# A change to a kernel

A Trainium2 kernel in raw Bass. Each change is traced through the code before it is run; then its result is given, and at the end why.

## The inputs

From the reference program:

~~~python
D_MODEL = 1024
BATCH = 1
SEQ = 256
DEPTH = 2
ATT_HEADS = 8
ATT_HEAD_DIM = 64
ATT_V_DIM = 2 * ATT_HEAD_DIM
ROPE_DIM = ATT_HEAD_DIM // 4
ROPE_THETA = 500000.0
Q_BLOCK = 128
SSM_INNER = 2 * D_MODEL
SSM_HEAD_DIM = 64
SSM_HEADS = SSM_INNER // SSM_HEAD_DIM
SSM_GROUPS = 8
SSM_STATE = 128
SSM_CONV = 5
SSM_CHUNK = 128
DT_MIN = 0.001
DT_MAX = 0.1
PEER_HEADS = 8
PEER_KEYS = 128
PEER_EXPERTS = PEER_KEYS * PEER_KEYS
PEER_KEY_DIM = 256
PEER_HALF = PEER_KEY_DIM // 2
PEER_TOPK = 16
PEER_BLOCK = 128
RMS_EPS = 1e-6
Q_COLS = ATT_HEADS * 2 * ATT_HEAD_DIM
K_COLS = ATT_HEADS * 2 * ATT_HEAD_DIM
V_COLS = ATT_HEADS * ATT_V_DIM
Z_COLS = SSM_INNER
XBC_COLS = SSM_INNER + 2 * SSM_GROUPS * SSM_STATE
DT_COLS = 2 * SSM_HEADS
GATE_COLS = 2 * D_MODEL
IN_COLS = Q_COLS + K_COLS + V_COLS + Z_COLS + XBC_COLS + DT_COLS + GATE_COLS
kernel_name = "hybrid_diffattn_ssd_peer_encoder"
~~~

The reference program's inputs, by name, type and shape:

~~~text
x: float32 [1, 256, 1024]
positions: int32 [1, 256]
norm1_g: float32 [2, 1024]
w_in: float32 [2, 1024, 11328]
gate_b: float32 [2, 2048]
diff_lam: float32 [2, 4, 64]
subln_g: float32 [2, 128]
w_att_br: float32 [2, 1024, 1024]
conv_w: float32 [2, 5, 4096]
conv_b: float32 [2, 4096]
dt_bias: float32 [2, 2, 32]
a_log: float32 [2, 2, 32]
d_skip: float32 [2, 32]
ssm_norm_g: float32 [2, 2048]
w_ssm_br: float32 [2, 2048, 1024]
w_out: float32 [2, 1024, 1024]
norm2_g: float32 [2, 1024]
peer_wq: float32 [2, 1024, 2048]
peer_keys: float32 [2, 8, 2, 128, 128]
peer_u: float32 [2, 16384, 1024]
peer_v: float32 [2, 16384, 1024]
final_g: float32 [1024]
~~~

## The kernel

This version passes the check below. Parts that the changes do not touch are left out, as marked.

~~~python
import math
from contextlib import ExitStack
import numpy as np
import concourse.bass as bass
from concourse import mybir
F32 = mybir.dt.float32
U32 = mybir.dt.uint32
I32 = mybir.dt.int32
ALU = mybir.AluOpType
ACT = mybir.ActivationFunctionType
AX = mybir.AxisListType
DEPTH, SEQ, DM = 2, 256, 1024
P = 128
TB = SEQ // P
KD = DM // P
HEADS, HD, VD = 8, 64, 128
ROPE = HD // 4
THETA = 500000.0
INNER, SH, SP_, GROUPS, STATE, CONV = 2048, 32, 64, 8, 128, 5
HPG = SH // GROUPS
XT = INNER // P
NXBC = (INNER + 2 * GROUPS * STATE) // P
PH, PK, TOPK = 8, 128, 16
EXPERTS = PK * PK
SLOTS = PH * TOPK
# ... lines 26 to 35 stand in the diff
    _at += _s
NPAR = _at
CONST_SIZES = [("ident", P), ("tri_le", P), ("tri_ge", P), ("ones", P), ("prot", P), ("iota", TOPK), ("freq", 1)]
CONST = {}
_at = 0
for _n, _s in CONST_SIZES:
    CONST[_n] = (_at, _at + _s)
    _at += _s
NCONST = _at
RING = 16
QUAD = 4
QUADS = RING // QUAD
WAVES = SLOTS // RING
# ... lines 49 to 51 left out
        self.sem, self.per_layer = sem, per_layer
    def at(self, layer, n):
        return layer * self.per_layer + n
# ... lines 55 to 60 left out
    def wait(self):
        self.eng.wait_ge(self.count.sem, self.count.at(self.layer, self.n))
def bc(ap, axis, n):
    shape = list(ap.shape)
    shape.insert(axis, n)
    return ap.unsqueeze(axis).broadcast_to(shape)
def encoder_kernel(nc, x, positions, consts, params, w_stream, w_dt, keys_t, norm2_rows, final_row,
                   peer_u, peer_v, out):
    with ExitStack() as ctx:
        base = [(nc.sbuf_base + 63) // 64 * 64]
        end = nc.sbuf_usable_end
        def place(at, name, shape, dt=F32):
            size = int(np.prod(shape[1:])) * 4
            assert at + size <= end, (name, at + size, end)
            return nc.alloc_sbuf_tensor_at(name, shape, dt, offset=at), (at + size + 31) // 32 * 32
# ... lines 76 to 78 left out
        x_tok = fixed("x_tok", [P, TB, DM])
        hT = fixed("hT", [P, KD, SEQ])
        w_ring = fixed("w_ring", [P, 2, 4096])
        cst = fixed("cst", [P, NCONST])
        cos_t = fixed("cos_t", [P, SEQ])
        sin_t = fixed("sin_t", [P, SEQ])
        par_all = fixed("par_all", [P, DEPTH, NPAR])
        par = fixed("par", [P, NPAR])
        wdt_all = fixed("wdt_all", [P, DEPTH, KD * 2 * SH])
# ... lines 88 to 100 left out
        def const(name):
            return cst[:, CONST[name][0]:CONST[name][1]]
        def param(name, i=0, n=None):
            a = PARAM[name][0] + i
            return par[:, a:(PARAM[name][1] if n is None else a + n)]
        ident, tri_le, tri_ge, ones = const("ident"), const("tri_le"), const("tri_ge"), const("ones")
        arena = base[0]
        at = arena
        xbc, at = place(at, "xbc", [P, NXBC, SEQ])
        qk, at = place(at, "qk", [P, 2 * HEADS, SEQ])
        x_fwd, _ = place(at - 2 * HEADS * SEQ * 4, "x_fwd", [P, TB, INNER])
        attT, _ = place(at, "attT", [P, KD, SEQ])
        x_bwd, _ = place(at, "x_bwd", [P, TB, INNER])
        v_tok, at = place(at + KD * SEQ * 4, "v_tok", [P, TB, DM])
        zT, at = place(at, "zT", [P, XT, SEQ])
        gateT, at = place(at, "gateT", [P, 2 * KD, SEQ])
        temps = at
        m_mat, at = place(at, "m_mat", [P, 2, 6, HPG, P])
        cbm, at = place(at, "cbm", [P, 2, 6, P])
        a_tri, at = place(at, "a_tri", [P, 4, HPG, P])
        y_grp, at = place(at, "y_grp", [P, 2, TB, HPG * SP_])
        dt_v, at = place(at, "dt_v", [P, TB, 2 * SH])
        a_v, at = place(at, "a_v", [P, TB, 2 * SH])
        f_col, at = place(at, "f_col", [P, TB, 2 * SH])
        off_b, at = place(at, "off_b", [P, 2 * SH])
        sp, at2 = place(temps + 16384, "sp", [P, 6, TB * 2 * SH])
        c_tmp, at2 = place(at2, "c_tmp", [P, 2, 2, SEQ])
        xn, _ = place(temps, "xn", [P, TB, DM])
        rot_tmp, at2 = place(at2, "rot_tmp", [P, 2, SEQ])
        e_buf, a3 = place(temps, "e_buf", [P, 2, 2, TB, SEQ])
        wT, a3 = place(a3, "wT", [P, 2, TB, SEQ])
        o_sq, a3 = place(temps, "o_sq", [P, TB * HEADS, VD])
        s_tmp, a3 = place(temps, "s_tmp", [P, 4, SEQ])
        y_sq2, _ = place(temps, "y_sq2", [P, 2, 2, SEQ])
        r_bc, _ = place(temps + 8192, "r_bc", [P, SEQ])
        trig, _ = place(temps, "trig", [P, 4, SEQ])
        pos_i, _ = place(temps + 8192, "pos_i", [P, SEQ], I32)
        o_view = a_tri[:].rearrange("p t r l -> p (t r l)").rearrange("p (b h e) -> p b h e", b=TB, h=HEADS)
        at = arena
        ring, at = place(at, "ring", [P, RING, DM])
# ... lines 141 to 152 stand in the diff
        ab_u, at = place(at, "ab_u", [P, 2, SLOTS], U32)
        ab_f, at = place(at, "ab_f", [P, 2, SLOTS])
        selv, at = place(at, "selv", [P, 2, SLOTS])
        ex_i, at = place(at, "ex_i", [P, TB, SLOTS], U32)
# ... lines 157 to 165 stand in the diff
        def two(b):
            return bank[b][:].rearrange("p (j t) -> p j t", j=2)
        def once(name):
            return ctx.enter_context(nc.semaphore(name))
        def sem(name, per_layer):
            return Count(once(name), per_layer)
        setup_loaded = once("setup_loaded")
        chunk_loaded = [sem(f"chunk_loaded{i}", 16 * CHUNKS // 2) for i in range(2)]
        chunk_begun = sem("chunk_begun", CHUNKS)
# ... lines 175 to 180 left out
        sq_done = sem("sq_done", 2)
# ... lines 182 to 184 left out
        bank_full = sem("bank_full", FILLS)
        bank_empty = sem("bank_empty", FILLS)
# ... lines 187 to 223 left out
        y_copied = sem("y_copied", GROUPS)
        y_turned = sem("y_turned", GROUPS)
        yz_ready = sem("yz_ready", GROUPS)
        ysq_ready = sem("ysq_ready", XT // 2)
        ysq_used = sem("ysq_used", XT // 2)
        yms_ready = sem("yms_ready", 1)
        yrms_ready = sem("yrms_ready", 1)
# ... lines 231 to 240 stand in the diff
        quad_free = sem("quad_free", QUADS * WAVES_LAYER)
        gelu_done = sem("gelu_done", TB)
        wgt_ready = sem("wgt_ready", TB)
        diag_ready = sem("diag_ready", TB * 3 * QUADS * WAVES)
        diag_used = sem("diag_used", 2 + TB * 3 * QUADS * WAVES)
        dve_step = sem("dve_step", DVE_STEPS)
        out_ready = once("out_ready")
# ... lines 248 to 252 left out
        def _(sync):
# ... lines 254 to 256 left out
            sync.dma_start(pos_i[:], positions.broadcast_to([P, SEQ])).then_inc(setup_loaded, 16)
            sync.dma_start(wdt_all[:], w_dt.rearrange("l p n -> p l n")).then_inc(setup_loaded, 16)
            for s in range(2):
                sync.dma_start(w_ring[:, s, :], w_stream[s]).then_inc(chunk_loaded[s].sem, 16)
            with sync.Fori(0, DEPTH * CHUNKS // 2 - 1) as i:
                for s in range(2):
                    sync.wait_ge(chunk_begun.sem, 2 * i + s + 2)
                    sync.dma_start(w_ring[:, s, :], w_stream[bass.ds(2 * i + s + 2, 1)].rearrange("a p n -> p (a n)"))\
                        .then_inc(chunk_loaded[s].sem, 16)
            sync.wait_ge(out_ready, 1)
            sync.dma_start(out[0].rearrange("(b p) d -> p b d", p=P), h2[:]).then_inc(stored, 16)
            sync.wait_ge(stored, 16)
        @block.tensor
        def _(pe):
            def wait(sig, n, L):
                pe.wait_ge(sig.sem, sig.at(L, n))
            def wait_alone(sig, value):
                value = pe.to_reg(value)
                pe.wait_ge(setup_loaded, 80)
                pe.wait_ge(sig.sem, value)
            pe.wait_ge(setup_loaded, 80)
            with pe.Fori(0, DEPTH) as L:
                def chunk_wait(c):
                    wait(chunk_loaded[c % 2], 16 * (c // 2 + 1), L)
                def turn_normed(u):
                    wait(xn_ready, u + 1, L)
                    for j in range(4):
                        for k in (2 * j, 2 * j + 1):
                            for b in range(TB):
                                ins = pe.transpose(two(j)[:, k % 2, b * P:(b + 1) * P],
                                                   xn[:, b, k * P:(k + 1) * P], ident)
                        ins.then_inc(bank_full.sem, 1)
                def project(slot, rhs, b0, full, ks=KD, tiles=4, free=lambda j: None):
                    w = w_ring[:, slot, :].rearrange("p (k n) -> p k n", k=ks)
                    for j in range(tiles):
                        if j % 2 == 0:
                            free(j // 2)
                        for k in range(ks):
                            ins = pe.matmul(two(b0 + j // 2)[:, j % 2, :], w[:, k, j * P:(j + 1) * P],
                                            rhs(k), start=(k == 0), stop=(k == ks - 1))
                            if j == 0 and k == 0:
                                ins.then_inc(chunk_begun.sem, 1)
                        if j % 2 == 1:
                            ins.then_inc(full.sem, 1)
                def half(c, u, m):
                    if u == 0:
                        chunk_wait(c)
                    wait(bank_empty, m - 1, L)
                    w = w_ring[:, c % 2, :].rearrange("p (k n) -> p k n", k=KD)
                    for j in (2 * u, 2 * u + 1):
                        for k in range(KD):
                            ins = pe.matmul(two(m % 2)[:, j % 2, :], w[:, k, j * P:(j + 1) * P], hT[:, k, :],
                                            start=(k == 0), stop=(k == KD - 1))
                            if j == 0 and k == 0:
                                ins.then_inc(chunk_begun.sem, 1)
                    ins.then_inc(bank_full.sem, 1)
                turn_normed(0)
                wait_alone(bank_empty, bank_empty.at(L, 4))
                with pe.Fori(0, 2) as i:
                    for s in range(2):
                        pe.wait_ge(chunk_loaded[s].sem, chunk_loaded[s].at(L, 16 * (i + 1)))
                        w = w_ring[:, s, :].rearrange("p (k n) -> p k n", k=KD)
                        for j in range(4):
                            m = 2 * s + j // 2
                            if j % 2 == 0:
                                pe.wait_ge(bank_empty.sem, bank_empty.at(L, M_QK + 4 * i + m - 1))
                            for k in range(KD):
                                ins = pe.matmul(two(m % 2)[:, j % 2, :], w[:, k, j * P:(j + 1) * P], hT[:, k, :],
                                                start=(k == 0), stop=(k == KD - 1))
                                if j == 0 and k == 0:
                                    ins.then_inc(chunk_begun.sem, 1)
                            if j % 2 == 1:
                                ins.then_inc(bank_full.sem, 1)
                for c in range(2):
                    for i in range(4 * c, 4 * c + 4):
                        wait(bank_empty, M_QK + i + 1, L)
# ... lines 333 to 336 left out
                    chunk_wait(C_V + c)
                    w = w_ring[:, c, :].rearrange("p (k n) -> p k n", k=KD)
                    for b in range(TB):
                        m = M_V + 2 * c + b
                        wait(bank_empty, m - 1, L)
                        for k in range(KD):
                            ins = pe.matmul(bank[m % 2][:], hT[:, k, b * P:(b + 1) * P], w[:, k, :],
                                            start=(k == 0), stop=(k == KD - 1))
                            if b == 0 and k == 0:
                                ins.then_inc(chunk_begun.sem, 1)
                        ins.then_inc(bank_full.sem, 1)
# ... lines 348 to 399 left out
                for j in range(4):
# ... lines 401 to 403 left out
                    ins.then_inc(bank_full.sem, 1)
                wait(bank_empty, M_ATT + 4, L)
                wait(cums_copied, 1, L)
                for c in range(2):
                    chunk_wait(C_ATT + c)
# ... lines 409 to 450 left out
                for g in range(GROUPS):
# ... lines 452 to 455 left out
                    if g < len(beside):
                        half(beside[g], 0, M_Z + 2 + 2 * g)
# ... lines 458 to 464 left out
                    for l in range(TB):
                        terms = [(0, 0, x_fwd), (2, 0, x_bwd), (5, 1, x_bwd)] if l == 0 else \
                                [(1, 1, x_fwd), (3, 1, x_bwd), (4, 0, x_fwd)]
                        for r in range(HPG):
                            h = HPG * g + r
                            col = l * HPG * SP_ + r * SP_
                            for n, (t, s, xs) in enumerate(terms):
                                ins = pe.matmul(bank[5 + p][:, col:col + SP_], m_mat[:, p, t, r, :],
                                                xs[:, s, h * SP_:(h + 1) * SP_], start=(n == 0), stop=(n == 2))
                    ins.then_inc(y_done.sem, 1)
                    if g < len(beside):
                        half(beside[g], 1, M_Z + 3 + 2 * g)
# ... lines 477 to 479 left out
                    for j in range(2):
                        for l in range(TB):
                            ins = pe.transpose(two(7)[:, j, l * P:(l + 1) * P], y_grp[:, p, l, j * P:(j + 1) * P], ident)
                    ins.then_inc(y_turned.sem, 1)
                for i in range(XT // 2):
                    wait(ysq_ready, i + 1, L)
                    for u in range(2):
                        ins = pe.matmul(bank[4][:, 0:SEQ], ones, y_sq2[:, i % 2, u, :],
# ... lines 488 to 490 left out
                wait(bank_empty, M_GSSM + 4, L)
                for c in range(4):
                    chunk_wait(C_SSM + c)
                    project(c % 2, lambda k: zT[:, k, :], c, mix_full, ks=XT, tiles=2)
                wait(mix_empty, 8, L)
                for c in range(2):
                    chunk_wait(C_OUT + c)
                    w = w_ring[:, c, :].rearrange("p (k n) -> p k n", k=KD)
                    for b in range(TB):
                        for k in range(KD):
                            ins = pe.matmul(bank[2 * c + b][:], gateT[:, k, b * P:(b + 1) * P], w[:, k, :],
                                            start=(k == 0), stop=(k == KD - 1))
                            if b == 0 and k == 0:
# ... lines 504 to 524 stand in the diff
                        wait(bank_empty, FILLS, L)
                    for n in range(2):
                        ins = pe.matmul(bank[b0 + n][:], ident, x_tok[:, b, n * 512:(n + 1) * 512], start=True,
                                        stop=False, skip_group_check=True)
                        if b == 0:
                            ins.then_inc(diag_used.sem, 1)
                    with pe.Fori(0, WAVES) as w:
                        for q in range(QUADS):
                            pe.wait_ge(gathered[q].sem,
                                       gathered[q].at(L, 16 * QUAD * (WAVES * (2 * b + 1) + w + 1)))
                            for s in range(3):
                                pe.wait_ge(diag_ready.sem, diag_ready.at(L, 3 * (QUADS * (WAVES * b + w) + q) + s + 1))
                                for n in range(2):
                                    ins = pe.matmul(bank[b0 + n][:], diag[:, s, :],
                                                    ring[:, QUAD * q + s, n * 512:(n + 1) * 512],
# ... lines 540 to 542 left out
        def _(act):
            def wait(sig, n, L):
                act.wait_ge(sig.sem, sig.at(L, n))
            def wait_alone(sig, value):
                value = act.to_reg(value)
                act.wait_ge(setup_loaded, 80)
                act.wait_ge(sig.sem, value)
            def squares(u, L):
                for b in range(TB):
                    ins = act.activation(xn[:, b, :], x_tok[:, b, :], ACT.Square, accum_out=ssq[:, b:b + 1])
# ... lines 553 to 555 left out
            def gained(m0, gain, L):
                for j in range(4):
                    wait(bank_full, m0 + j + 1, L)
                    for k in (2 * j, 2 * j + 1):
                        ins = act.activation(hT[:, k, :], two(j)[:, k % 2, :], ACT.Copy, scale=param(gain, k, 1))
                    ins.then_inc(bank_empty.sem, 1)
# ... lines 562 to 566 left out
            with act.Fori(0, DEPTH) as L:
# ... lines 568 to 570 left out
                act.activation(aneg[:], param("alog"), ACT.Exp).then_inc(alog_exp.sem, 1)
                gained(0, "n1g", L)
                for i in range(8):
                    wait(bank_full, M_QK + i + 1, L)
                    act.activation(qk[:, 2 * i:2 * i + 2, :], two(i % 2), ACT.Copy).then_inc(bank_empty.sem, 1)
                for i in range(4):
                    c, b = divmod(i, 2)
                    wait(bank_full, M_V + i + 1, L)
                    act.activation(v_tok[:, b, c * 512:(c + 1) * 512], bank[i % 2][:], ACT.Copy).then_inc(bank_empty.sem, 1)
# ... lines 580 to 585 left out
                def exps(h):
# ... lines 587 to 590 left out
                    for c in range(2):
                        for b in range(TB):
                            ins = act.activation(e_buf[:, p, c, b, :], two(2 + c)[:, b, :], ACT.Exp,
                                                 bias=nb[:, p, c, b:b + 1], scale=HD ** -0.5,
                                                 accum_out=sums[:, p, c, b:b + 1])
                    ins.then_inc(exp_done.sem, 1)
                def raw(j):
                    wait(bank_full, M_XBC + j + 1, L)
                    act.activation(xbc[:, 2 * j:2 * j + 2, :], two(j % 2), ACT.Copy).then_inc(bank_empty.sem, 1)
# ... lines 600 to 603 left out
                for h in range(HEADS):
# ... lines 605 to 613 left out
                    act.activation(wT[:, p], two(4 + p), ACT.Copy).then_inc(wT_ready.sem, 1)
# ... lines 615 to 617 left out
                def gate(m, tile):
                    wait(bank_full, m + 1, L)
# ... lines 620 to 622 left out
                    ins.then_inc(bank_empty.sem, 1)
# ... lines 624 to 628 left out
                for j in range(4):
                    wait(bank_full, M_ATT + j + 1, L)
                    act.activation(attT[:, 2 * j:2 * j + 2, :], two(4 + j), ACT.Copy, scale=subg[:, 0:1])\
                        .then_inc(bank_empty.sem, 1)
                def aside(m):
# ... lines 634 to 637 left out
                    wait(bank_full, m + 1, L)
                    act.activation(zT[:, 2 * i:2 * i + 2, :], two(i % 2), ACT.Silu).then_inc(bank_empty.sem, 1)
                def copy_y(g):
# ... lines 641 to 643 left out
                    act.activation(y_grp[:, g % 2], bank[5 + g % 2][:].rearrange("p (l n) -> p l n", l=TB), ACT.Copy)\
# ... lines 645 to 649 left out
                def cross_exps(g, t):
# ... lines 651 to 654 left out
                    for r in range(HPG):
                        ins = act.activation(m_mat[:, g % 2, t, r, :], bank[2 + src % 2][:, r * P:(r + 1) * P], ACT.Exp,
                                             bias=off_b[:, col + r:col + r + 1])
                    ins.then_inc(offexp_done.sem, 1)
                def cross_cb(g):
# ... lines 660 to 662 left out
                    act.activation(cbm[:, g % 2, 4:6, :], bank[4][:, P:3 * P].rearrange("p (t l) -> p t l", t=2), ACT.Copy)\
                        .then_inc(cboff_copied.sem, 1)
                aside(M_Z)
                aside(M_Z + 1)
# ... lines 667 to 671 left out
                for g in range(GROUPS):
# ... lines 673 to 675 left out
                    if g < 5:
                        aside(M_Z + 2 + 2 * g)
# ... lines 678 to 682 left out
                    if g < 5:
                        aside(M_Z + 3 + 2 * g)
# ... lines 685 to 687 left out
                        wait(ysq_used, i - 1, L)
                    act.activation(y_sq2[:, i % 2], zT[:, 2 * i:2 * i + 2, :], ACT.Square).then_inc(ysq_ready.sem, 1)
                wait(yms_ready, 1, L)
                act.activation(r_bc[:], r_bc[:], ACT.Sqrt).then_inc(yrms_ready.sem, 1)
                wait(mix_empty, 12, L)
                act.dma_start(keys[:], keys_t[bass.ds(L, 1)].rearrange("a p (t k) -> p (a t) k", k=PK))\
                    .then_inc(peer_loaded.sem, 16)
                act.dma_start(g2row[:], norm2_rows[bass.ds(L, 1)].broadcast_to([P, DM])).then_inc(peer_loaded.sem, 16)
# ... lines 696 to 713 stand in the diff
                    with act.Fori(0, WAVES) as w:
                        for q in range(QUADS):
                            for s in range(3):
                                n = 3 * (QUADS * (WAVES * b + w) + q) + s
                                wait_alone(diag_used, diag_used.at(L, n + 1))
                                act.activation(diag[:, s, :], ident, ACT.Copy,
                                               scale=wgt[:, b, bass.ds(RING * w + QUAD * q + s, 1)])\
                                    .then_inc(diag_ready.sem, 1)
            wait(x_ready, 1, DEPTH)
            act.dma_start(g2row[:], final_row.broadcast_to([P, DM])).then_inc(peer_loaded.sem, 16)
            squares(0, DEPTH)
        @block.vector
        def _(dve):
            def wait(sig, n, L):
                dve.wait_ge(sig.sem, sig.at(L, n))
            def wait_alone(sig, value):
                value = dve.to_reg(value)
                dve.wait_ge(setup_loaded, 80)
                dve.wait_ge(sig.sem, value)
# ... lines 733 to 743 left out
            trig_do(dve.tensor_scalar(trig[:, 0, :], trig[:, 0, :], const("freq"), None, ALU.mult))
            for side, quarter in ((2, 0.0), (3, 0.25)):
                trig_do(dve.tensor_scalar(trig[:, 1, :], trig[:, 0, :], 1.0 / (2 * math.pi), quarter, ALU.mult, ALU.add))
                trig_do(dve.tensor_scalar(trig[:, 1, :], trig[:, 1, :], MAGIC, None, ALU.add))
                trig_do(dve.tensor_scalar(trig[:, 1, :], trig[:, 1, :], -MAGIC, None, ALU.add))
                for n, t in enumerate((T1, T2, T3)):
                    trig_do(dve.scalar_tensor_tensor(out=trig[:, side, :], in0=trig[:, 1, :], scalar=-t,
                                                     in1=trig[:, 0 if n == 0 else side, :], op0=ALU.mult, op1=ALU.add))
                if quarter:
                    trig_do(dve.tensor_scalar(trig[:, side, :], trig[:, side, :], math.pi / 2, None, ALU.add))
# ... lines 754 to 756 left out
            with dve.Fori(0, DEPTH) as L:
                st = Steps(dve, dve_step, L)
                def step(ins):
                    st.do(ins)
                    st.wait()
# ... lines 762 to 764 left out
                def normed(u):
                    wait(sq_done, u + 1, L)
                    dve.tensor_scalar(rms[:], ssq[:], 1.0 / DM, EPS, ALU.mult, ALU.add).then_inc(ms_ready.sem, 1)
# ... lines 768 to 778 left out
                dve.tensor_reduce(lam2[:], lamp[:], AX.X, ALU.add).then_inc(lam_in.sem, 1)
# ... lines 780 to 785 left out
                for i in range(HEADS):
# ... lines 787 to 792 left out
                    dve.tensor_tensor(pair, pair, rot_tmp[:], ALU.add).then_inc(rot_empty.sem, 1)
                wait(dt_proj, 1, L)
                dve.tensor_tensor(sp[:, 0, :].rearrange("p (b n) -> p b n", b=TB),
                                  bank[3][:, 0:2 * 2 * SH].rearrange("p (b n) -> p b n", b=TB),
                                  bc(param("dtb"), 1, TB), ALU.add).then_inc(dt_abs_in.sem, 1)
# ... lines 798 to 811 left out
                dve.tensor_tensor(a_v[:], dt_v[:], bc(aneg[:], 1, TB), ALU.mult).then_inc(a_ready.sem, 1)
# ... lines 813 to 822 left out
                def convolve(j):
                    wait(bank_empty, M_XBC + j + 1, L)
# ... lines 825 to 871 left out
                dve.tensor_scalar(ossq[:], ossq[:], 1.0 / VD, EPS, ALU.mult, ALU.add).then_inc(oms_ready.sem, 1)
                wait(orms_ready, 1, L)
                step(dve.reciprocal(ossq[:], ossq[:]))
                dve.tensor_tensor(o16, o16, bc(ossq[:], 2, VD), ALU.mult).then_inc(att_normed.sem, 1)
# ... lines 876 to 880 left out
                wait(bank_empty, M_ATT, L)
                for i in range(4):
                    wait(mix_full, i + 1, L)
                    g = gateT[:, 2 * i:2 * i + 2, :]
                    dve.tensor_tensor(g, two(i), g, ALU.mult).then_inc(mix_empty.sem, 1)
# ... lines 886 to 906 left out
                def decay_times_cb(g):
# ... lines 908 to 913 left out
                    for t in range(4):
                        wait(dec_exp, 4 * g + t + 1, L)
                        dve.tensor_tensor(m_mat[:, p, t], m_mat[:, p, t], bc(cbm[:, p, t, :], 1, HPG), ALU.mult)
                    wait(offexp_done, 2 * g + 2, L)
                    wait(cboff_copied, g + 1, L)
                    dve.tensor_tensor(m_mat[:, p, 4:6], m_mat[:, p, 4:6], bc(cbm[:, p, 4:6, :], 2, HPG), ALU.mult)\
                        .then_inc(m_ready.sem, 1)
                def skip_and_gate(g):
                    wait(y_turned, g + 1, L)
                    for j in range(2):
                        t = 2 * g + j
                        ins = dve.scalar_tensor_tensor(out=xbc[:, t, :], in0=xbc[:, t, :], scalar=param("dsk", t, 1),
                                                       in1=two(7)[:, j, :], op0=ALU.mult, op1=ALU.add)
                    step(ins)
                    wait(bank_empty, M_Z + g + 1, L)
# ... lines 929 to 943 left out
                for t in range(XT):
                    wait(ysq_ready, t // 2 + 1, L)
                    ins = dve.tensor_scalar(zT[:, t, :], zT[:, t, :], param("sng", t, 1), None, ALU.mult)
                ins.then_inc(m_scaled.sem, 1)
                wait(ysq_used, XT // 2, L)
                dve.tensor_scalar(r_bc[:], bank[4][:, 0:SEQ], 1.0 / INNER, EPS, ALU.mult, ALU.add)\
                    .then_inc(yms_ready.sem, 1)
                wait(yrms_ready, 1, L)
                wait(bank_empty, M_NORM2, L)
                step(dve.reciprocal(r_bc[:], r_bc[:]))
                step(dve.tensor_tensor(gateT[:, KD:2 * KD, :], gateT[:, KD:2 * KD, :], bc(r_bc[:], 1, KD), ALU.mult))
                for i in range(4):
                    wait(mix_full, 4 + i + 1, L)
                    step(dve.tensor_tensor(s_tmp[:, 0:2, :], two(i), gateT[:, KD + 2 * i:KD + 2 * i + 2, :], ALU.mult))
                    g = gateT[:, 2 * i:2 * i + 2, :]
                    dve.tensor_tensor(g, g, s_tmp[:, 0:2, :], ALU.add).then_inc(mix_empty.sem, 1)
                    wait(mix_empty, 4 + i + 1, L)
                for i in range(4):
                    c, b = divmod(i, 2)
                    wait(mix_full, 8 + i + 1, L)
                    xs = x_tok[:, b, c * 512:(c + 1) * 512]
                    dve.tensor_tensor(xs, bank[i][:], xs, ALU.add).then_inc(mix_empty.sem, 1)
                normed(1)
# ... lines 967 to 975 stand in the diff
                    for t in top:
                        ins = dve.max_index(idxs[:, b, t, 0:8], vals[:, b, t, 0:8], sc[:, b, t, :])
                    step_alone(ins)
                    for t in top:
                        ins = dve.match_replace(sc[:, b, t, :], vals[:, b, t, 0:8], sc[:, b, t, :], NEG)
                    step_alone(ins)
                    for t in top:
                        ins = dve.max(vals[:, b, t, 8:16], sc[:, b, t, :])
                    step_alone(ins)
# ... lines 985 to 1053 stand in the diff
                        ins = dve.tensor_tensor(x_tok[:, b, n * 512:(n + 1) * 512], bank[4 + 2 * b + n][:],
                                                acc_v[:, n * 512:(n + 1) * 512], ALU.add)
                    ins.then_inc(x_ready.sem, 1)
                    wait_alone(x_ready, x_ready.at(L, b + 2))
                assert st.n == DVE_STEPS, st.n
            dve.wait_ge(sq_done.sem, sq_done.at(DEPTH, 1))
            dve.tensor_scalar(rms[:], ssq[:], 1.0 / DM, EPS, ALU.mult, ALU.add).then_inc(ms_ready.sem, 1)
            dve.wait_ge(rms_ready.sem, rms_ready.at(DEPTH, 1))
            dve.reciprocal(rstd[:], rms[:]).then_inc(fin_step, 1)
            dve.wait_ge(fin_step, 1)
            dve.wait_ge(peer_loaded.sem, peer_loaded.at(DEPTH, 16))
            for b in range(TB):
                ins = dve.scalar_tensor_tensor(out=h2[:, b, :], in0=x_tok[:, b, :], scalar=rstd[:, b:b + 1], in1=g2row[:],
# ... lines 1067 to 1069 left out
        def _(pool):
            def wait(sig, n, L):
                pool.wait_ge(sig.sem, sig.at(L, n))
            def wait_alone(*waits):
                waits = [(sig, pool.to_reg(value)) for sig, value in waits]
                pool.wait_ge(setup_loaded, 80)
                for sig, value in waits:
                    pool.wait_ge(sig.sem, value)
            pool.wait_ge(setup_loaded, 80)
            with pool.Fori(0, DEPTH) as L:
                wait(a_ready, 1, L)
                wait(bank_full, M_ATT + 4, L)
                for g in range(GROUPS):
                    for t in range(4):
                        d, b = divmod(t, 2)
                        if g >= 1:
                            wait(f_done, 4 * (g - 1) + t + 1, L)
                        pool.tensor_tensor(a_tri[:, t], bc(tri_ge if d else tri_le, 1, HPG),
                                           bc(a_v[:, b, d * SH + HPG * g:d * SH + HPG * (g + 1)], 2, P), ALU.mult)\
                            .then_inc(atri_ready.sem, 1)
                def wave(b, table, w, half, opening):
                    n = WAVES * (2 * b + table) + w
                    pool.tensor_copy(stage[:, half, :], ex_i[:, b, bass.ds(RING * w, RING)]).then_inc(staged.sem, 1)
                    for q in range(QUADS):
# ... lines 1094 to 1096 left out
                        if not (opening and b == 0 and table == 0):
                            waits.append((quad_free, quad_free.at(L, QUADS * (n - 1) + q + 1)))
                        if table == 0 and b > 0:
                            waits.append((diag_used, diag_used.at(L, 2 + 3 * QUADS * WAVES * b)))
                        if table == 1 and not opening:
                            waits.append((diag_used, diag_used.at(L, 2 + 3 * (QUADS * (WAVES * b + w - 1) + q + 1))))
                        wait_alone(*waits)
                        for s in range(QUAD):
                            r = QUAD * q + s
                            pool.indirect_dma_start(ring[:, r, :], None, peer_v if table else peer_u,
# ... lines 1107 to 1120 stand in the diff
def _features(v):
    return v.reshape(DEPTH, -1, P).transpose(0, 2, 1)
def _rows(v):
    return np.broadcast_to(v.reshape(DEPTH, 1, -1), (DEPTH, P, v[0].size))
def _constants():
    c = np.zeros((P, NCONST), np.float32)
    col = {k: slice(*v) for k, v in CONST.items()}
    i = np.arange(P)
# ... lines 1129 to 1132 left out
    half = ROPE // 2
    prot = np.zeros((P, P), np.float32)
    freq = np.zeros(P, np.float32)
    for c0 in range(0, P, HD):
        for j in range(half):
            prot[c0 + half + j, c0 + j] = -1.0
            prot[c0 + j, c0 + half + j] = 1.0
            freq[c0 + j] = freq[c0 + half + j] = np.float32(THETA ** (-2.0 * j / ROPE))
    c[:, col["prot"]] = prot
    c[:, col["iota"]] = np.arange(TOPK)
    c[:, col["freq"]] = freq[:, None]
    return c
def kernel(x, positions, norm1_g, w_in, gate_b, diff_lam, subln_g, w_att_br, conv_w, conv_b, dt_bias, a_log, d_skip,
# ... lines 1146 to 1155 left out
    w_stream = np.concatenate([
        _columns(w[:, :, q0:v0], 4), _columns(w[:, :, v0:z0], 2), _columns(w[:, :, x0:d0], 8),
        _columns(w[:, :, g0:g0 + DM], 2), _columns(a["w_att_br"], 2), _columns(w[:, :, z0:x0], 4),
        _columns(w[:, :, g0 + DM:n], 2), _columns(a["w_ssm_br"], 4), _columns(a["w_out"], 2), _columns(a["peer_wq"], 4)], axis=1)
# ... lines 1160 to 1162 left out
    row0 = np.array([[l * EXPERTS] for l in range(DEPTH)], np.float32)
    params = np.concatenate([
        _features(a["norm1_g"]), _features(a["norm2_g"]), _features(a["ssm_norm_g"]), conv, _features(a["conv_b"]),
        _features(a["gate_b"]), _features(a["subln_g"]), _features(skip), _rows(a["dt_bias"]), _rows(a["a_log"]),
        _rows(a["diff_lam"]), _rows(lam_init), _rows(row0)], axis=2)
# ... lines 1168 to 1181 left out
    ins, maps = [], {}
# ... lines 1183 to 1190 left out
~~~

## The check

Each version is built for the chip and then run in the instruction-level simulator with its race detector on. The run must end, and the outputs must be finite and agree with the reference within bounds. A version can fail by a data race, a semaphore race, a deadlock, NaN or inf, wrong values, a read of memory that it has not written, or a refusal by the build. The simulator fills memory that was never written with NaN and refuses most reads of bytes that still belong to an earlier tile.

## Change 1, to the kernel above

~~~diff
--- before.py
+++ after.py
@@ -26,10 +26,14 @@
 EPS = 1e-6
 NEG = -3.0e38
 C_QK, C_V, C_XBC, C_GATT, C_ATT, C_Z, C_GSSM, C_SSM, C_OUT, C_WQ, CHUNKS = 0, 4, 6, 14, 16, 18, 22, 24, 28, 30, 34
-M_QK, M_V, M_XBC, M_GATT, M_ATT, M_Z, M_GSSM, M_NORM2, M_QRY, M_KEYS, FILLS = 4, 12, 16, 32, 36, 40, 48, 52, 56, 64, 72
+M_QK, M_V, M_XBC, M_GATT, M_ATT, M_Z, M_GSSM, M_NORM2, M_ROUTE, FILLS = 4, 12, 16, 32, 36, 40, 48, 52, 56, 72
+ROUTE_FILLS = [("q", 0), ("q", 1), ("q", 2), ("s", 0, 0), ("s", 0, 1), ("q", 3), ("q", 4), ("s", 1, 0), ("s", 1, 1),
+               ("q", 5), ("q", 6), ("s", 2, 0), ("s", 2, 1), ("q", 7), ("s", 3, 0), ("s", 3, 1)]
 PARAM_SIZES = [("n1g", KD), ("n2g", KD), ("sng", XT), ("cw", NXBC * CONV), ("cb", NXBC), ("gb", 2 * KD),
                ("sub", 1), ("dsk", XT), ("dtb", 2 * SH), ("alog", 2 * SH), ("lam", 4 * HD), ("laminit", 1), ("row0", 1)]
 PARAM = {}
+FILL = {f: M_ROUTE + i for i, f in enumerate(ROUTE_FILLS)}
+PARTS = PH // 2
 _at = 0
 for _n, _s in PARAM_SIZES:
     PARAM[_n] = (_at, _at + _s)
@@ -141,12 +145,11 @@
         sc, at = place(at, "sc", [P, TB, 2 * PH, PK])
         h2, at = place(at, "h2", [P, TB, DM])
         keys, at = place(at, "keys", [P, 2 * PH, PK])
-        qryT, _ = place(at, "qryT", [P, 2 * PH, SEQ])
-        cand, at = place(at, "cand", [P, PH, TOPK, TOPK])
-        eq, at = place(at, "eq", [P, PH, TOPK, TOPK])
-        g2row, at = place(at, "g2row", [P, DM])
+        cand, at = place(at, "cand", [P, 2, TOPK, TOPK])
+        eq, at = place(at, "eq", [P, 2, TOPK, TOPK])
         vals, at = place(at, "vals", [P, TB, 2 * PH, TOPK])
         idxs, at = place(at, "idxs", [P, TB, 2 * PH, TOPK], U32)
+        g2row, at = place(at, "g2row", [P, DM])
         best, at = place(at, "best", [P, TB, PH, TOPK])
         posn, at = place(at, "posn", [P, TB, PH, TOPK], U32)
         idxf, at = place(at, "idxf", [P, 2 * PH, TOPK])
@@ -157,9 +160,10 @@
         gsum, at = place(at, "gsum", [P, TB, PH])
         gate_w, at = place(at, "gate_w", [P, TB, PH, TOPK])
         act_u, at = place(at, "act_u", [P, TB, SLOTS])
+        stage, at = place(at, "stage", [P, 2, RING], U32)
+        qryT, _ = place(at, "qryT", [P, 2 * PH, SEQ])
         gel, at = place(at, "gel", [P, TB, SLOTS])
         wgt, at = place(at, "wgt", [P, TB, SLOTS])
-        stage, at = place(at, "stage", [P, 2, RING], U32)
         diag, at = place(at, "diag", [P, 3, P])
         acc_v, at = place(at, "acc_v", [P, DM])
         bank = [ctx.enter_context(nc.psum_tensor(f"bank{i}", [P, 512], F32)) for i in range(8)]
@@ -231,10 +235,9 @@
         m_scaled = sem("m_scaled", 1)
         peer_loaded = sem("peer_loaded", 32)
         h2_ready = sem("h2_ready", 1)
-        sc_copied = sem("sc_copied", 8)
         best_shift = sem("best_shift", TB)
         best_exp = sem("best_exp", TB)
-        experts_ready = sem("experts_ready", TB)
+        experts_ready = sem("experts_ready", TB * PARTS)
         WAVES_LAYER = 2 * TB * WAVES
         staged = sem("staged", WAVES_LAYER)
         gathered = [sem(f"gathered{q}", 16 * QUAD * WAVES_LAYER) for q in range(QUADS)]
@@ -504,21 +507,31 @@
                                 ins.then_inc(chunk_begun.sem, 1)
                         ins.then_inc(mix_full.sem, 1)
                 turn_normed(1)
-                wait(bank_empty, M_QRY, L)
-                for c in range(4):
-                    chunk_wait(C_WQ + c)
-                    m = M_QRY + 2 * c
-                    project(c % 2, lambda k: hT[:, k, :], 0, bank_full, free=lambda j: wait(bank_empty, m + j - 1, L))
-                wait(peer_loaded, 32, L)
-                for i in range(8):
-                    b, c = divmod(i, 4)
-                    m = M_KEYS + i
-                    wait(bank_empty, M_KEYS if i == 0 else m - 3, L)
-                    for j in range(4):
-                        t = 4 * c + j
-                        ins = pe.matmul(bank[m % 4][:, j * PK:(j + 1) * PK], qryT[:, t, b * P:(b + 1) * P], keys[:, t, :],
-                                        start=True, stop=True)
-                    ins.then_inc(bank_full.sem, 1)
+                wait(bank_empty, M_ROUTE, L)
+                for kind, i, *block_of in ROUTE_FILLS:
+                    if kind == "q":
+                        c, u = divmod(i, 2)
+                        if u == 0:
+                            chunk_wait(C_WQ + c)
+                        wait(bank_empty, FILL["q", i - 2] + 1 if i >= 2 else M_ROUTE, L)
+                        w = w_ring[:, c % 2, :].rearrange("p (k n) -> p k n", k=KD)
+                        for j in (2 * u, 2 * u + 1):
+                            for k in range(KD):
+                                ins = pe.matmul(two(i % 2)[:, j % 2, :], w[:, k, j * P:(j + 1) * P], hT[:, k, :],
+                                                start=(k == 0), stop=(k == KD - 1))
+                                if j == 0 and k == 0:
+                                    ins.then_inc(chunk_begun.sem, 1)
+                        ins.then_inc(bank_full.sem, 1)
+                    else:
+                        b = block_of[0]
+                        if i == 0 and b == 0:
+                            wait(peer_loaded, 32, L)
+                        wait(bank_empty, FILL["q", 2 * i + 1] + 1, L)
+                        for j in range(4):
+                            t = 4 * i + j
+                            ins = pe.matmul(bank[2 + b][:, j * PK:(j + 1) * PK], qryT[:, t, b * P:(b + 1) * P],
+                                            keys[:, t, :], start=True, stop=True)
+                        ins.then_inc(bank_full.sem, 1)
                 for b in range(TB):
                     b0 = 4 + 2 * b
                     if b == 0:
@@ -696,18 +709,18 @@
                 squares(1, L)
                 gained(M_NORM2, "n2g", L)
                 wait(h2_ready, 1, L)
-                for i in range(8):
-                    wait(bank_full, M_QRY + i + 1, L)
-                    act.activation(qryT[:, 2 * i:2 * i + 2, :], two(i % 2), ACT.Copy).then_inc(bank_empty.sem, 1)
-                for i in range(8):
-                    b, c = divmod(i, 4)
-                    wait(bank_full, M_KEYS + i + 1, L)
-                    act.activation(sc[:, b, 4 * c:4 * c + 4, :], bank[i % 4][:].rearrange("p (t k) -> p t k", k=PK), ACT.Copy)\
-                        .then_inc(bank_empty.sem, 1)
+                for kind, i, *block_of in ROUTE_FILLS:
+                    if kind == "q":
+                        wait(bank_full, FILL["q", i] + 1, L)
+                        act.activation(qryT[:, 2 * i:2 * i + 2, :], two(i % 2), ACT.Copy).then_inc(bank_empty.sem, 1)
+                    else:
+                        b = block_of[0]
+                        wait(bank_full, FILL["s", i, b] + 1, L)
+                        act.activation(sc[:, b, 4 * i:4 * i + 4, :], bank[2 + b][:].rearrange("p (t k) -> p t k", k=PK),
+                                       ACT.Copy).then_inc(bank_empty.sem, 1)
                 for b in range(TB):
                     wait(best_shift, b + 1, L)
                     act.activation(gate_w[:, b], gate_w[:, b], ACT.Exp).then_inc(best_exp.sem, 1)
-                for b in range(TB):
                     wait(quad_free, QUADS * WAVES * (2 * b + 1), L)
                     act.activation(gel[:, b, :], act_u[:, b, :], ACT.Gelu).then_inc(gelu_done.sem, 1)
                     wait(wgt_ready, b + 1, L)
@@ -967,9 +980,10 @@
                 wait(peer_loaded, 32, L)
                 wait(xn_ready, 2, L)
                 dve.tensor_tensor(h2[:], xn[:], bc(g2row[:], 1, TB), ALU.mult).then_inc(h2_ready.sem, 1)
-                for b in range(TB):
-                    wait_alone(bank_empty, bank_empty.at(L, M_KEYS + 4 * (b + 1)))
-                    top = range(2 * PH)
+                def route(c, b):
+                    wait_alone(bank_empty, bank_empty.at(L, FILL["s", c, b] + 1))
+                    top = range(4 * c, 4 * c + 4)
+                    heads = range(2 * c, 2 * c + 2)
                     for t in top:
                         ins = dve.max(vals[:, b, t, 0:8], sc[:, b, t, :])
                     step_alone(ins)
@@ -985,69 +999,90 @@
                     for t in top:
                         ins = dve.max_index(idxs[:, b, t, 8:16], vals[:, b, t, 8:16], sc[:, b, t, :])
                     step_alone(ins)
-                    wait(bank_empty, FILLS, L)
-                    v4 = vals[:, b].rearrange("p (h c) k -> p h c k", c=2)
+                    v4 = vals[:, b, 4 * c:4 * c + 4].rearrange("p (h c) k -> p h c k", c=2)
                     step_alone(dve.tensor_tensor(cand[:], bc(v4[:, :, 0, :], 3, TOPK), bc(v4[:, :, 1, :], 2, TOPK), ALU.add))
                     flat = cand[:].rearrange("p h i j -> p h (i j)")
-                    for h in range(PH):
-                        ins = dve.max(best[:, b, h, 0:8], flat[:, h, :])
+                    for h in heads:
+                        ins = dve.max(best[:, b, h, 0:8], flat[:, h % 2, :])
                     step_alone(ins)
-                    for h in range(PH):
-                        ins = dve.max_index(posn[:, b, h, 0:8], best[:, b, h, 0:8], flat[:, h, :])
+                    for h in heads:
+                        ins = dve.max_index(posn[:, b, h, 0:8], best[:, b, h, 0:8], flat[:, h % 2, :])
                     step_alone(ins)
-                    for h in range(PH):
-                        ins = dve.match_replace(flat[:, h, :], best[:, b, h, 0:8], flat[:, h, :], NEG)
+                    for h in heads:
+                        ins = dve.match_replace(flat[:, h % 2, :], best[:, b, h, 0:8], flat[:, h % 2, :], NEG)
                     step_alone(ins)
-                    for h in range(PH):
-                        ins = dve.max(best[:, b, h, 8:16], flat[:, h, :])
+                    for h in heads:
+                        ins = dve.max(best[:, b, h, 8:16], flat[:, h % 2, :])
                     step_alone(ins)
-                    for h in range(PH):
-                        ins = dve.max_index(posn[:, b, h, 8:16], best[:, b, h, 8:16], flat[:, h, :])
+                    for h in heads:
+                        ins = dve.max_index(posn[:, b, h, 8:16], best[:, b, h, 8:16], flat[:, h % 2, :])
                     step_alone(ins)
-                    pv = posn[:, b].rearrange("p h k -> p (h k)")
-                    dve.tensor_scalar(ab_u[:, 0, :], pv, 4, None, ALU.logical_shift_right)
-                    dve.tensor_scalar(ab_u[:, 1, :], pv, 15, None, ALU.bitwise_and)
-                    step(dve.tensor_copy(idxf[:], idxs[:, b]))
-                    step(dve.tensor_copy(ab_f[:], ab_u[:]))
-                    i4 = idxf[:].rearrange("p (h c) k -> p h c k", c=2)
-                    for c in range(2):
-                        step(dve.tensor_tensor(eq[:].rearrange("p h k j -> p (h k) j"), bc(ab_f[:, c, :], 2, TOPK),
-                                               bc(const("iota"), 1, SLOTS), ALU.is_equal))
-                        step(dve.tensor_tensor(eq[:], eq[:], bc(i4[:, :, c, :], 2, TOPK), ALU.mult))
-                        step(dve.tensor_reduce(selv[:, c, :], eq[:].rearrange("p h k j -> p (h k) j"), AX.X, ALU.add))
-                    step(dve.scalar_tensor_tensor(out=selv[:, 0, :], in0=selv[:, 0, :], scalar=float(PK),
-                                                  in1=selv[:, 1, :], op0=ALU.mult, op1=ALU.add))
-                    dve.tensor_scalar(ex_i[:, b, :], selv[:, 0, :], param("row0"), None, ALU.add)\
+                    slots = slice(2 * c * TOPK, 2 * (c + 1) * TOPK)
+                    pv = posn[:, b].rearrange("p h k -> p (h k)")[:, slots]
+                    dve.tensor_scalar(ab_u[:, 0, slots], pv, 4, None, ALU.logical_shift_right)
+                    dve.tensor_scalar(ab_u[:, 1, slots], pv, 15, None, ALU.bitwise_and)
+                    step(dve.tensor_copy(idxf[:, 4 * c:4 * c + 4], idxs[:, b, 4 * c:4 * c + 4]))
+                    step(dve.tensor_copy(ab_f[:, :, slots], ab_u[:, :, slots]))
+                    i4 = idxf[:, 4 * c:4 * c + 4].rearrange("p (h c) k -> p h c k", c=2)
+                    for half in range(2):
+                        step(dve.tensor_tensor(eq[:].rearrange("p h k j -> p (h k) j"), bc(ab_f[:, half, slots], 2, TOPK),
+                                               bc(const("iota"), 1, 2 * TOPK), ALU.is_equal))
+                        step(dve.tensor_tensor(eq[:], eq[:], bc(i4[:, :, half, :], 2, TOPK), ALU.mult))
+                        step(dve.tensor_reduce(selv[:, half, slots], eq[:].rearrange("p h k j -> p (h k) j"), AX.X, ALU.add))
+                    step(dve.scalar_tensor_tensor(out=selv[:, 0, slots], in0=selv[:, 0, slots], scalar=float(PK),
+                                                  in1=selv[:, 1, slots], op0=ALU.mult, op1=ALU.add))
+                    dve.tensor_scalar(ex_i[:, b, slots], selv[:, 0, slots], param("row0"), None, ALU.add)\
                         .then_inc(experts_ready.sem, 1)
+                def shift(b):
                     dve.tensor_tensor(gate_w[:, b], best[:, b], best[:, b, :, 0:1].broadcast_to([P, PH, TOPK]),
                                       ALU.subtract).then_inc(best_shift.sem, 1)
+                def softmax(b):
                     wait(best_exp, b + 1, L)
                     step(dve.tensor_reduce(gsum[:, b], gate_w[:, b], AX.X, ALU.add))
                     step(dve.reciprocal(gsum[:, b], gsum[:, b]))
                     step_alone(dve.tensor_tensor(gate_w[:, b], gate_w[:, b], bc(gsum[:, b], 2, TOPK), ALU.mult))
+                def dots(b, w):
+                    for q in range(QUADS):
+                        dve.wait_ge(gathered[q].sem, gathered[q].at(L, 16 * QUAD * (WAVES * 2 * b + w + 1)))
+                        for s in range(QUAD):
+                            row = ring[:, QUAD * q + s, :]
+                            ins = dve.scalar_tensor_tensor(out=row, in0=row, scalar=1.0, in1=h2[:, b, :],
+                                                           op0=ALU.mult, op1=ALU.mult,
+                                                           accum_out=act_u[:, b, bass.ds(RING * w + QUAD * q + s, 1)])
+                        ins.then_inc(quad_free.sem, 1)
+                def add_rows(b, w):
+                    for q in range(QUADS):
+                        n = QUADS * (WAVES * (2 * b + 1) + w) + q
+                        dve.wait_ge(gathered[q].sem, gathered[q].at(L, 16 * QUAD * (WAVES * (2 * b + 1) + w + 1)))
+                        dve.wait_ge(quad_free.sem, quad_free.at(L, n))
+                        dve.scalar_tensor_tensor(out=acc_v[:], in0=ring[:, QUAD * q + 3, :],
+                                                 scalar=wgt[:, b, bass.ds(RING * w + QUAD * q + 3, 1)],
+                                                 in1=acc_v[:], op0=ALU.mult, op1=ALU.add).then_inc(quad_free.sem, 1)
                 for b in range(TB):
-                    with dve.Fori(0, WAVES) as w:
-                        for q in range(QUADS):
-                            dve.wait_ge(gathered[q].sem, gathered[q].at(L, 16 * QUAD * (WAVES * 2 * b + w + 1)))
-                            for s in range(QUAD):
-                                row = ring[:, QUAD * q + s, :]
-                                ins = dve.scalar_tensor_tensor(out=row, in0=row, scalar=1.0, in1=h2[:, b, :],
-                                                               op0=ALU.mult, op1=ALU.mult,
-                                                               accum_out=act_u[:, b, bass.ds(RING * w + QUAD * q + s, 1)])
-                            ins.then_inc(quad_free.sem, 1)
+                    if b == 0:
+                        route(0, 0)
+                        route(1, 0)
+                        dots(0, 0)
+                        route(2, 0)
+                        dots(0, 1)
+                        route(3, 0)
+                        shift(0)
+                    softmax(b)
+                    with dve.Fori(2 if b == 0 else 0, WAVES) as w:
+                        dots(b, w)
+                    wait_alone(bank_empty, bank_empty.at(L, FILLS))
                     step(dve.memset(acc_v[:], 0.0))
                     wait(gelu_done, b + 1, L)
                     dve.tensor_tensor(wgt[:, b, :], gel[:, b, :], gate_w[:, b].rearrange("p h k -> p (h k)"), ALU.mult)\
                         .then_inc(wgt_ready.sem, 1)
                     wait_alone(wgt_ready, wgt_ready.at(L, b + 1))
-                    with dve.Fori(0, WAVES) as w:
-                        for q in range(QUADS):
-                            n = QUADS * (WAVES * (2 * b + 1) + w) + q
-                            dve.wait_ge(gathered[q].sem, gathered[q].at(L, 16 * QUAD * (WAVES * (2 * b + 1) + w + 1)))
-                            dve.wait_ge(quad_free.sem, quad_free.at(L, n))
-                            dve.scalar_tensor_tensor(out=acc_v[:], in0=ring[:, QUAD * q + 3, :],
-                                                     scalar=wgt[:, b, bass.ds(RING * w + QUAD * q + 3, 1)],
-                                                     in1=acc_v[:], op0=ALU.mult, op1=ALU.add).then_inc(quad_free.sem, 1)
+                    if b == 0:
+                        for c in range(PARTS):
+                            add_rows(0, c)
+                            route(c, 1)
+                        shift(1)
+                    with dve.Fori(PARTS if b == 0 else 0, WAVES) as w:
+                        add_rows(b, w)
                     wait(quad_free, QUADS * WAVES * (2 * b + 2), L)
                     wait(diag_used, 2 + 3 * QUADS * WAVES * (b + 1), L)
                     for n in range(2):
@@ -1107,14 +1142,17 @@
                                                     bass.IndirectOffsetOnAxis(ap=stage[:, half, r:r + 1], axis=0))\
                                 .then_inc(gathered[q].sem, 16)
                 for b in range(TB):
-                    wait_alone((experts_ready, experts_ready.at(L, b + 1)))
                     for table in range(2):
+                        if table == 0:
+                            wait_alone((experts_ready, experts_ready.at(L, PARTS * b + 1)))
                         wave(b, table, 0, 0, True)
                         wave(b, table, 1, 1, False)
                         with pool.Fori(1, WAVES // 2) as i:
+                            if table == 0:
+                                wait_alone((experts_ready, experts_ready.at(L, PARTS * b + 1 + i)))
                             wave(b, table, 2 * i, 0, False)
                             wave(b, table, 2 * i + 1, 1, False)
-DVE_STEPS = 129
+DVE_STEPS = 249
 def _columns(w, parts):
     d, k, n = w.shape
     return w.reshape(d, k // P, P, parts, n // parts).transpose(0, 3, 2, 1, 4).reshape(d, parts, P, -1)
~~~

### Trace

1. Hunks in order.
   - Constants: `M_QRY`/`M_KEYS` become `M_ROUTE`=56, with 16 ordered fills up to `FILLS`=72, plus `FILL` and `PARTS`=4.
   - Layout: `cand` and `eq` shrink to 2 heads, `g2row` moves behind `idxs`, `stage` moves before `gel`, and `qryT` moves onto `gel`/`wgt`/`diag`/`acc_v`.
   - Semaphores: `sc_copied` goes and `experts_ready` counts 8 per layer.
   - PE: q fills use banks 0/1, s fills banks 2/3.
   - Activation: copies follow the same list, and the two `b` loops merge.
   - Vector: `route(c, b)`, `shift`, `softmax`, `dots` and `add_rows` are interleaved.
   - Pool: it waits on `experts_ready` per part. `DVE_STEPS` becomes 249.

2. Layout, offsets from the arena. `ring` takes 0-64K, `sc` 64-80K, `h2` 80-88K, `keys` 88-96K. Then `cand` 96-98K, `eq` 98-100K, `vals` 100-102K, `idxs` 102-104K, `g2row` 104-108K. `best`, `posn`, `idxf`, `ab_u`, `ab_f`, `selv` and `ex_i` (1K each) reach 115K. `gsum` (64 bytes), `gate_w`, `act_u` and `stage` (128 bytes) end at 117K+192. `qryT` covers 117K+192 to 133K+192. `gel`, `wgt`, `diag` and `acc_v` end at 124K+704, inside `qryT`. The footprint is not near growth.

3. `vals` and `idxs` now lie on `xn` (96-104K). Can a route write them while `xn` is still read? PE transposes read `xn`, and `h2` reads it on Vector. `route(0,0)` waits `FILL["s",0,0] + 1` = 60. Activation reaches that only after `gained(M_NORM2...)`, which waited for the transposes, and after `wait(h2_ready, 1, L)`. Both readers are finished.

4. `g2row` at 104K lies on `r_bc` (104-105K) and on `m_mat`. Its DMA is issued after `wait(mix_empty, 12, L)`. Vector's last `r_bc` read, the `gateT` product, is a `step` before mix_empty 5, and the PE reads of `m_mat` precede mix_full. The final `g2row` load follows `x_ready`. The overlap is ordered.

5. `qryT` against its tenants. PE reads `qryT` last in fill ("s",3,1), number 71. Activation writes `gel` and `diag` only after its own `wait(bank_full, 72)`. Vector writes `acc_v` and `wgt` after `wait_alone(bank_empty, bank_empty.at(L, FILLS))`. Routing, `dots`, `act_u` and `stage` all lie below 117K+192, so the early gathers do not touch it. The older `a_tri` (126-134K) had its last readers before the SSM output. No writer meets a live `qryT`.

6. PE fills. Positions: q0 56, q1 57, q2 58, s00 59, s01 60, q3 61, q4 62, s10 63, s11 64, q5 65, q6 66, s20 67, s21 68, q7 69, s30 70, s31 71. q2 waits 57, so bank 0 is empty. q3 waits 58, so bank 1 is empty. q7 waits FILL q5+1 = 66. s00 waits 58: q0 and q1 are in `qryT` (tiles 0-3). s10 waits 62: that covers q3, and also s00/s01, so banks 2/3 are free. s2 waits 66 > 65, s3 waits 70 > 69. All reused banks were drained, which matters because the Trainium skill's PSUM page says two engines on one bank and quadrant collide.

7. Banks 0-3 before the list: `wait(bank_empty, M_ROUTE)` =56 follows the four gained copies. Is `chunk_begun` still one per chunk? `j == 0 and k == 0` occurs only for u=0, hence once; a later chunk's begin follows the previous chunk's last matmul in program order, and matmuls complete in that order. `keys` has `wait(peer_loaded, 32, L)`.

8. Activation drains in the same list order with `FILL + 1` waits, 57 to 72, one `bank_empty` increment each. PE's waits always name an earlier fill, so no cycle arises.

9. `route` shapes. Part c has tiles 4c..4c+3, heads 2c and 2c+1, slots 32c..32c+31. `cand` is [P,2,16,16]; `flat[:, h % 2]` picks the head. `ab_f[:, half, slots]` broadcasts to [P,32,16], matching `eq` viewed as (2·16),16 and iota over 32. `i4` is [P,2,2,16] and broadcasts to [P,2,16,16]. Slot arithmetic matches the old flat h·16+k.

10. Vector reuse of `cand`, `eq`, `ab_u`: the last reads (`max_index`, `tensor_reduce`, `ab_f` copy) are each stepped before the next route. `selv`'s unstepped read feeding `ex_i` meets its own slots again only in the other block, many stepped waits later. The two `ab_u` writes precede a stepped `idxf` copy and then the `ab_f` copy.

11. Step count. One route: 5 + 1 + 5 + 2 + 6 + 1 = 20. Two routings gave 40, eight give 160; 129 + 120 = 249, which the assertion requires. Softmax and memset counts are unchanged.

12. Pool. Waves 0 and 1 read slots 0-31, part 0, after `experts_ready` 4b+1. With i=1, waves 2,3 (slots 32-63) wait 4b+2; with i=3, waves 6,7 wait 4b+4. For table 1 all parts were already observed. For b=1 the base is 5, met by `route(0,1)`. Concurrent `ex_i` writes touch other slots.

13. Deadlock by hand. `dots(0,0)` needs gathers of wave 0, needing only part 0, already routed. Wave 1's gathers wait `quad_free` q+1, raised by `dots(0,0)`. `dots(0,1)` needs only part 0 as well. `softmax(0)` waits for the exp, which Activation issues after s31; PE reaches that without Vector. `Fori(2, WAVES)` then has parts 1-3 ready. Total `quad_free` from block 0's `dots` is 32, Activation's gelu condition.

14. Second half. `add_rows(0,0)` waits `quad_free` 32+q; after it 36, and `add_rows(0,1)` begins at 36, across `route(0,1)`. The Fori starts at w=4 with n=48, matching 16 increments from w=0..3. Activation in block 0 needs no `best_shift` 2 for diags, so table 1 proceeds. Its exp for block 1 follows the diag loop, and Vector asks for `best_exp` 2 only after finishing block 0. Pool's block 1 needs `diag_used` 98, which PE gives without Vector's block 1. No circle.

15. Early ring writes during routing: `ring` holds dead `xbc`, `x_fwd`, `x_bwd`, `v_tok`; PE still reads `hT`, `w_ring`, `qryT` and `keys`, all outside 0-64K. The `stage` reuse waits stand partly in left-out lines, unchanged; wave 2's copy follows `quad_free` waits proving wave 0's gathers landed.

16. Next layer: `sp`, `c_tmp` and `rot_tmp` (112-121K) cover `ex_i`, `stage`, `diag`. DVE waited on all gathers and on full `diag_used` before `x_ready`, which orders those readers.

17. Operands remain in SBUF, and Pool touches no PSUM. The riskiest new access is `vals` over `xn`, closed by `wait(h2_ready, 1, L)` ahead of the copies `route` waits for; next is `acc_v` over `qryT`, closed by the FILLS wait. No fault was found, so the forecast is a pass; the remaining doubt lies in left-out lines and builder limits.

Verdict before the run: it passes the check (chance of passing: 87 in 100).

### Result

The version passed the check.

## Why change 1 passed

A near version failed with a data race:

~~~text
RaceCondition: Single-core race (core 0)
WRITE(xn_89) without proper synchronization with prior op WRITE(g2row_105) that updates peer_loaded to 32, but this WRITE only waited on peer_loaded >= 0. The prior op is SDMA packets on HWDGE queue of Activation (qActDynamicHW) engines 0,1,2,3,4,5,6,7,8,9,10,11,12,13,14,15 (#1 on engine 0).
[cut]
~~~

From that version to this one:

~~~diff
--- before.py
+++ after.py
@@ -148,7 +148,7 @@
         cand, at = place(at, "cand", [P, 2, TOPK, TOPK])
         eq, at = place(at, "eq", [P, 2, TOPK, TOPK])
-        g2row, at = place(at, "g2row", [P, DM])
         vals, at = place(at, "vals", [P, TB, 2 * PH, TOPK])
         idxs, at = place(at, "idxs", [P, TB, 2 * PH, TOPK], U32)
+        g2row, at = place(at, "g2row", [P, DM])
         best, at = place(at, "best", [P, TB, PH, TOPK])
         posn, at = place(at, "posn", [P, TB, PH, TOPK], U32)
~~~

The easiest place to break is the row load beside `squares(1, L)`. Activation issues `act.dma_start(g2row[:], ...)` after `wait(mix_empty, 12, L)`. The `squares(1, L)` that follows writes `xn` with no printed wait on `peer_loaded`, so the two are safe only if their bytes are disjoint.

`temps` is at 96K from the arena, so `xn` is 96K to 104K. With `cand` and `eq` at 2 KiB each, `eq` ends at 100K. The near version put `g2row` there, at 100K to 104K, the upper half of `xn`. Its message names that pair: WRITE(xn_89) against the DMA's WRITE(g2row_105), waited only to `peer_loaded` >= 0. The write is likely the one in `squares(1, L)`.

Here `vals` and `idxs` take 100K to 104K and `g2row` 104K to 108K, disjoint from `xn`. `vals` and `idxs` are written by Vector in `route`, which first waits for a `bank_empty` count of 60, that is, for fill 59 to be drained. Activation reaches that only after `wait(h2_ready, 1, L)`, when `xn` is dead. At 104K, `r_bc` had its last read before the DMA's `mix_empty` wait.

The deciding rule is in the Trainium skill's DMA page: only the full completion count shows that data has landed, and issue order does not. In the kernel before the change, `cand` and `eq` took 8 KiB each, so `g2row` began at 112K.

The trace in hindsight. The forecast was right. Steps 2 and 3 together give the deciding fact, `g2row` at 104K to 108K and `xn` at 96K to 104K, but no step compares them. Step 4 tests `g2row` only against `r_bc` and `m_mat`, and never asks whether the DMA may still be in flight when `squares(1, L)` writes `xn`; step 17 ranks `vals` over `xn` as riskiest instead. Recounts agree: fills 56 to 71, 20 steps a route, 129 + 120 = 249, `diag_used` 98. Step 15 leans partly on left-out lines for the `stage` waits. The pass settles those waits in the simulator and the builder limits in the build; it shows no run on a chip.

To carry over. When a change shrinks or reorders buffers laid over an earlier phase's memory, recompute each DMA destination's bytes and compare them with every buffer written between the DMA's issue and the wait for its full count, including writes by the issuing engine.
